# A change to a kernel

A Trainium2 kernel in raw Bass. Each change is traced through the code before it is run; then its result is given, and at the end why.

## The inputs

From the reference program:

~~~python
D_MODEL = 2048
BATCH = 1
SEQ = 512
DEPTH = 2
HEAD_DIM = 128
ROPE_DIM = HEAD_DIM // 4
ROPE_THETA = 500000.0
Q_BLOCK = 128
NSA_HEADS = 6
NSA_KV_HEADS = 2
NSA_GROUP = NSA_HEADS // NSA_KV_HEADS
CMP_LEN = 32
CMP_STRIDE = 16
SLC_LEN = 64
SLC_TOPK = 16
WINDOW = 512
FORCE_BONUS = 1.0e4
GDN_HEADS = 6
GDN_CONV = 4
GDN_CHUNK = 64
SB_HEADS = 4
NSA_W = NSA_HEADS * HEAD_DIM
KV_W = NSA_KV_HEADS * HEAD_DIM
GDN_W = GDN_HEADS * HEAD_DIM
SB_W = SB_HEADS * HEAD_DIM
MIX_W = NSA_W + GDN_W + SB_W
IN_SPLITS = (NSA_W, KV_W, KV_W, KV_W, KV_W, KV_W, KV_W, 3 * NSA_HEADS, NSA_W,
             3 * GDN_W, GDN_HEADS, GDN_HEADS, GDN_W,
             SB_W, SB_W, SB_W, SB_W)
IN_COLS = sum(IN_SPLITS)
DEEPNORM_ALPHA = (2 * DEPTH) ** 0.25
DEEPNORM_BETA = (8 * DEPTH) ** -0.25
LN_EPS = 1e-5
RMS_EPS = 1e-6
NEG_INF = -1e30
kernel_name = 'hybrid_nsa_gdn_stickbreak_trunk'
~~~

The reference program's inputs, by name, type and shape:

~~~text
x: float32 [1, 512, 2048]
c: float32 [1, 2048]
positions: int32 [1, 512]
w_mod: float32 [2, 2048, 6144]
b_mod: float32 [2, 6144]
w_in: float32 [2, 2048, 8222]
w_out: float32 [2, 2048, 2048]
ln_g: float32 [2, 2048]
ln_b: float32 [2, 2048]
cmp_pe_k: float32 [2, 32, 128]
cmp_pe_v: float32 [2, 32, 128]
cmp_w1_k: float32 [2, 4096, 128]
cmp_w2_k: float32 [2, 128, 128]
cmp_w1_v: float32 [2, 4096, 128]
cmp_w2_v: float32 [2, 128, 128]
gdn_conv_w: float32 [2, 4, 2304]
gdn_a_log: float32 [2, 6]
gdn_dt_bias: float32 [2, 6]
gdn_norm_g: float32 [2, 128]
~~~

## The kernel

This version passes the check below. Parts that the changes do not touch are left out, as marked.

~~~python
from contextlib import ExitStack
import numpy as np
import concourse.bass as bass
from concourse import mybir
F32 = mybir.dt.float32
F32R = mybir.dt.float32r
I32 = mybir.dt.int32
ALU = mybir.AluOpType
ACT = mybir.ActivationFunctionType
AX = mybir.AxisListType.X
P = 128
# ... lines 12 to 18 stand in the diff
N_CMP = (SEQ - CMP_LEN) // CMP_STRIDE + 1
SCALE = HD ** -0.5
ALPHA = (2 * DEPTH) ** 0.25
# ... lines 22 to 29 left out
KT = DM // P
TT = SEQ // P
# ... lines 32 to 34 left out
MIX_T = (NSA_W + GDN_W + SB_W) // P
SMALL_HALVES = 4
def mixed(tiles, m_each, m_first=0):
    items, m = [], m_first
    for i, t in enumerate(tiles):
        for half in range(2):
# ... lines 41 to 59 left out
LEVELS = (2, 4, 8, 16, 32)
def layout(has_next):
    group = len(group_items(has_next))
    at, n = {"group": SMALL_HALVES, "group_len": group}, SMALL_HALVES + KVH * group
# ... lines 64 to 80 left out
SMALL = {"w2": 2 * HD, "taps": TAPS * 18, "norm_g": 1, "pe": 2 * CMP_LEN,
         "dt_bias": GDN_H, "a_log": GDN_H, "ln_before": 2 * KT}
SMALL_AT, SMALL_W = {}, 0
for _name, _w in SMALL.items():
    SMALL_AT[_name] = (SMALL_W, _w)
    SMALL_W += _w
# ... lines 87 to 108 stand in the diff
    blocks["cmp_mul"] = seen.reshape(P, -1)
    rot = np.zeros((P, 2 * ROPE_HALF))
# ... lines 111 to 119 left out
    at, where = 0, {}
# ... lines 121 to 123 left out
    return np.concatenate([np.asarray(b, np.float32) for b in blocks.values()], 1), where
def build(nc, x, positions, c, b_mod, mod0, small_cols, stream, small, lns, const, out, where, layers=DEPTH):
    x_norm = nc.dram_tensor("x_norm", (TT, P, DM), F32, kind="Internal").ap()
    ctx = ExitStack()
    with ctx:
        def sb(name, shape, dt=F32):
            return ctx.enter_context(nc.sbuf_tensor(name, shape, dt))
        h_hi = sb("h_hi", [P, KT, SEQ], F32R)
        h_lo = sb("h_lo", [P, KT, SEQ], F32R)
        yT = sb("yT", [P, MIX_T, SEQ])
        ring = sb("ring", [P, NS, HALF])
        w_hi = sb("w_hi", [P, 2, HALF], F32R)
        w_lo = sb("w_lo", [P, 2, HALF], F32R)
        acc = sb("acc", [P, DM])
        cst = sb("cst", [P, const.shape[1]])
        rope_cs = sb("rope_cs", [2 * ROPE_HALF, 2, SEQ])
# ... lines 140 to 145 stand in the diff
        modT = sb("modT", [P, 2, KT])
        ident_r = sb("ident_r", [P, P], F32R)
        causal_r = sb("causal_r", [P, P], F32R)
        h_mod = sb("h_mod", [P, 2, KT])
# ... lines 150 to 155 left out
        tiny = sb("tiny", [P, 40])
# ... lines 157 to 161 left out
        def C(name, parts=P):
            at, n = where[name]
            return cst[0:parts, at:at + n]
# ... lines 165 to 169 left out
        taps, gnorm = small_part("taps"), small_part("norm_g")
        ident, ones = C("ident"), C("ones")
# ... lines 172 to 177 left out
        bank = [ctx.enter_context(nc.psum_tensor(f"bank{i}", [P, SEQ], F32)) for i in range(8)]
        PJ, SB_, TB, OB, MB = bank[0:2], bank[2:4], bank[4:6], bank[6], bank[7]
        XT = [bank[4], bank[5], bank[2], bank[3]]
        ODD = [bank[0], bank[1], bank[6], bank[7]]
        def A(i, parts=P):
            return arena[0:parts, i, :]
        def tiles(ap):
# ... lines 185 to 196 stand in the diff
        qT, szq, z_raw, z_tanh = [A(8), A(9)], [A(10), A(11)], A(12), A(13)
        v_raw = [A(14), A(15)]
# ... lines 199 to 202 left out
        semaphores = {}
        def S(name):
# ... lines 205 to 212 stand in the diff
                   "o_used": 8, "rec_vn": 1, "rec_state": 1, "gdn_lv_y": 1, "lb_ready": 1,
                   "sb_exp": 1, "sb_pv": 1}
# ... lines 215 to 218 left out
        def after(name, n):
            return n + CREDITS.get(name, 0)
# ... lines 221 to 223 left out
            S(name)
        block = ctx.enter_context(nc.Block())
# ... lines 226 to 234 stand in the diff
        sb_2_fill = spread(2 * KT, [1] * SB_STEPS)
        sb_3_fill = spread(KT, [1, 1, 1] + [0] * (SB_STEPS - 3))
# ... lines 237 to 260 left out
        def _(sp):
# ... lines 262 to 270 left out
            for l in range(layers):
# ... lines 272 to 278 left out
                def load(first, n):
                    with sp.Fori(0, n // NS) as n4:
                        for i in range(NS):
                            sp.wait_ge(S(f"raw_free{i}"), n4 + ((HALVES_AT[l] + first) // NS + 1))
# ... lines 283 to 287 left out
                if l < layers - 1:
                    sp.wait_ge(S("y_ready"), after("y_ready", l * 16 + NSA_H + GDN_H))
# ... lines 290 to 299 left out
        def _(pe):
            mm, tr = pe.matmul, pe.transpose
            def each_tile(dst, lhs, rhs):
                for t in range(TT):
# ... lines 304 to 313 stand in the diff
                    at = slice(t * P, (t + 1) * P)
                    last = tr(dst[:, at], src[:, at], ident)
                return last
            def column_tile(tile, split, b, k0, k1):
                for k in range(k0, k1):
                    half, i = divmod(k, KT // 2)
                    if k == 0:
                        pe.wait_ge(S("p_copied"), tile)
                    if i == 0 or k == k0:
                        pe.wait_ge(S("split_ready"), split + half + 1)
# ... lines 324 to 342 left out
            for l in range(layers):
# ... lines 344 to 371 left out
                for t in range(TT):
                    last = mm(MB[:, t * 32:t * 32 + N_SMALL], A(16, N_SMALL)[:, t * P:(t + 1) * P],
                              ident[0:N_SMALL, 0:N_SMALL], start=True, stop=True)
                last.then_inc(S("smallT_done"), 1)
# ... lines 376 to 382 stand in the diff
                        column_tile(l * LAYER_TILES + g * GROUP_TILES + tile,
                                    split_of_group(l, g) + 2 * tile, tile % 2, k0, k1)
# ... lines 385 to 430 left out
                    for r in range(GROUP):
                        H = G * GROUP + r
                        q = qT[r % 2]
                        for s in range(NSA_STEPS):
# ... lines 435 to 463 left out
                            if s == 2:
                                pe.wait_ge(S("cmp_pT_ready"), H + 1)
                                pe.wait_ge(S("y_ready"), after("y_ready", l * 16 + g * GROUP + r))
# ... lines 467 to 484 left out
                                last.then_inc(S("pv_done"), 1)
                    if l < DEPTH - 1:
# ... lines 487 to 504 stand in the diff
                    for s in range(GDN_STEPS):
# ... lines 506 to 512 stand in the diff
                            transposes(TB[0], A(0)).then_inc(S("gdn_kT"), 1)
                        if s == 1:
# ... lines 515 to 520 stand in the diff
                            transposes(MB, A(17)).then_inc(S("gdn_iT"), 1)
# ... lines 522 to 581 stand in the diff
                        if fill is sb_3_fill:
                            for i, k0, k1 in parts(fill, s):
# ... lines 584 to 586 left out
                        if s == 0:
                            pe.wait_ge(S("y_ready"), after("y_ready", l * 16 + NSA_H + GDN_H + h))
                            pe.wait_ge(S("p_copied"), after("p_copied", tile_of_lot(l, GDN_H + h) + 3))
                            transposes(MB, raw[:, 2, TAPS - 1:]).then_inc(S("sb_vT"), 1)
# ... lines 591 to 655 left out
        def _(act):
            def fn(*args, **kw):
                made = act.activation(*args, **kw)
                act.drain()
                return made
# ... lines 661 to 666 left out
            def copy_ended(l, h, fill, s):
                for i in ended(fill, s):
                    copy_lot(l, h + (1 if i < LOT - 1 else 2), (i + 1) % LOT)
# ... lines 670 to 680 left out
            for l in range(layers):
                for k in range(KT):
                    if k % 2 == 0 or k == 1:
                        act.wait_ge(S("h_even"), l * (KT // 2) + k // 2 + 1)
                    if k % 2:
# ... lines 686 to 688 left out
                        fn(A(16 + k % 4), XT[k % 4][:, :], ACT.Identity, scale=h_mod[:, 0, k:k + 1],
                           bias=h_mod[:, 1, k:k + 1]).then_inc(S("h_odd"), 1)
# ... lines 691 to 714 left out
                with act.Fori(0, KVH) as g:
# ... lines 716 to 747 left out
                    for r in range(GROUP):
                        H = G * GROUP + r
                        for s in range(NSA_STEPS):
# ... lines 751 to 759 left out
                            if s == 0:
                                act.wait_ge(S("cmp_scored2"), H + 1)
                                fn(cmp_s, cmp_s, ACT.Exp).then_inc(S("cmp_exp"), 1)
                            if 1 <= s <= 8:
# ... lines 764 to 766 left out
                                fn(prob[u % 2][:, 0:w], SB_[(u + 1) % 2][:, 0:w], ACT.Exp, scale=SCALE,
                                   bias=tiny[:, u:u + 1], accum_out=tiny[:, 8 + u:9 + u]).then_inc(S("exp_done"), 1)
                            if 2 <= s <= 9:
# ... lines 770 to 773 left out
                                fn(probT[u % 2][:, 0:w], TB[(u + 1) % 2][:, 0:w], ACT.Copy)\
                                    .then_inc(S("pt_ready"), 1)
# ... lines 776 to 859 stand in the diff
                    for s in range(SB_STEPS):
                        if not last:
                            copy_ended(l, h + GDN_H, fill, s)
                        elif ended(fill, s):
                            copy_lot(l, N_LOTS - 1, LOT - 1)
                        if s == 0:
                            act.wait_ge(S("y_ready"), after("y_ready", l * 16 + NSA_H + GDN_H + h))
                        if s == (3 if last else 0):
                            fn(A(4), raw[:, 3, TAPS - 1:], ACT.Tanh, scale=0.5).then_inc(S("sb_ztanh"), 1)
                        if s < TT:
# ... lines 870 to 874 left out
                            fn(e, e, ACT.Ln, bias=1.0).then_inc(S("sb_ln"), 1)
                        if 1 <= s <= TT:
# ... lines 877 to 879 left out
                            fn(A(16 - s % 2)[:, 0:w], A(13 + (s - 1) % 2)[:, 0:w], ACT.Exp).then_inc(S("sb_exp"), 1)
                        if last and s >= 3:
                            for k in range((s - 3) * 5, (s - 2) * 5):
                                fn(h_hi[:, k, :], yT[:, k, :], ACT.Copy).then_inc(S("y_hi"), 1)
# ... lines 884 to 906 left out
                fn(tiny[:, 20:24], tiny[:, 16:20], ACT.Exp, scale=-0.5).then_inc(S("rstd_ready"), 1)
                act.wait_ge(S("nmr_ready"), l + 1)
                for t in range(2 if l < layers - 1 else 1):
                    fn(xres[:, t, :], xres[:, t, :], ACT.Identity, scale=tiny[:, 20 + t:21 + t],
                       bias=tiny[:, 36 + t:37 + t]).then_inc(S("norm_act"), 1)
# ... lines 912 to 918 left out
        @block.gpsimd
        def _(pool):
# ... lines 921 to 927 stand in the diff
            pool.wait_ge(S("const_in"), 48)
            two_pi = 2 * np.pi
            c1 = 6.28125
            c2 = float(np.float32(two_pi - c1))
# ... lines 932 to 934 left out
            def ts(*args):
                pool.tensor_scalar(*args)
                pool.drain()
            pool.tensor_copy(n, pos.bitcast(I32))
            pool.drain()
            ts(angle, n, C("misc", 32)[:, 0:1], None, M)
            for i, phase in enumerate((np.pi / 2, 0.0)):
# ... lines 942 to 945 left out
                for step, c_ in enumerate((c1, c2, c3)):
                    ts(part, n, -c_, None, M)
                    pool.tensor_tensor(r, part, angle if step == 0 else r, Ad)
                    pool.drain()
# ... lines 950 to 992 left out
        def _(dve):
            def drained(op):
                def run(*args, **kw):
                    made = op(*args, **kw)
# ... lines 997 to 999 left out
            tt, ts, stt, cp, reduce, reciprocal, bn_stats, bn_aggr, fill = map(drained, (
                dve.tensor_tensor, dve.tensor_scalar, dve.scalar_tensor_tensor, dve.tensor_copy,
                dve.tensor_reduce, dve.reciprocal, dve.bn_stats, dve.bn_aggr, dve.memset))
            M, Ad, Su, Mx = ALU.mult, ALU.add, ALU.subtract, ALU.max
# ... lines 1004 to 1036 left out
            for l in range(layers):
# ... lines 1038 to 1081 left out
                with dve.Fori(0, KVH) as g:
# ... lines 1083 to 1107 left out
                    first = CMP_LEN - 1
# ... lines 1109 to 1116 left out
                    for r in range(GROUP):
# ... lines 1118 to 1155 left out
                        stt(yT[:, bass.ds(g * GROUP + r, 1), :].rearrange("p a n -> p (a n)"), OB[:, :], 0.5,
                            szq[r % 2], M, M).then_inc(S("y_ready"), 1)
# ... lines 1158 to 1163 left out
                per_token = lambda i: over(coef_h[:, i, :].unsqueeze(2), BIG)
                conv_heads = taps.rearrange("p (k h) -> p k h", h=GDN_H)
                def conv(h, src, dst, part, first, end):
                    if first == 0:
                        dve.wait_ge(S("p_copied"), after("p_copied", tile_of_lot(l, h) + src + 1))
                    for k in range(first, end):
                        tap, x_ = conv_h[:, k, part:part + 1], raw[:, src, k:k + SEQ]
                        if k == 0:
                            ts(A(dst), x_, tap, None, M)
                        else:
                            stt(A(dst), x_, tap, A(dst), M, Ad)
                    if end == TAPS:
                        sync().then_inc(S("gdn_conv"), 1)
# ... lines 1177 to 1251 stand in the diff
                            tt(tiles(A(9)), tiles(TB[0][:, :]), per_token(5), M)
# ... lines 1253 to 1289 stand in the diff
                def stick(h, kind, items, first_k, more=0):
                    last = kind == "sb_3"
                    B = l * SB_H + h
                    for i in range(2):
                        dve.wait_ge(S("p_copied"), after("p_copied", tile_of_lot(l, GDN_H + h) + i + 1))
                        ts(A(i), raw[:, i, TAPS - 1:], (1.0, SCALE)[i], None, M).then_inc(S(f"raw_used{i}"), 1)
                    sync().then_inc(S("sb_qk"), 1)
                    dve.wait_ge(S("sb_vT"), B + 1)
                    cp(A(2), MB[:, :]).then_inc(S("sb_v"), 1)
                    dve.sem_inc(S("raw_used2"), 1)
                    def silu_of_z():
                        dve.wait_ge(S("sb_ztanh"), B + 1)
                        stt(A(3), A(4), 1.0, raw[:, 3, TAPS - 1:], Ad, M).then_inc(S("raw_used3"), 1)
# ... lines 1303 to 1386 left out
def weight_stream(w_mod, w_in, w1_k, w1_v, w_out):
# ... lines 1388 to 1394 left out
    def part(l, first, items, k_first=0):
        for item in items:
            loads.append(lot_tile(l, first + item[1])[item[2]] if item[0] == "C"
                         else mod_half(l, 2, item[1] + 2 * k_first))
    for l in range(DEPTH):
        for g in range(KVH):
            tiles = [halves(columns(w_in, start, g)[l]) for start in (C_KC, C_VC, C_KS, C_VS, C_KW, C_VW)]
# ... lines 1402 to 1423 left out
def small_weights(w2_k, w2_v, conv_w, norm_g, pe_k, pe_v, dt_bias, a_log, ln_g, ln_b):
    taps = conv_w.reshape(DEPTH, TAPS * 18, P).swapaxes(1, 2)
    rows = [np.broadcast_to(v[:, None, :], (DEPTH, P, GDN_H)) for v in (dt_bias, a_log)]
    before = [np.roll(v, 1, 0).reshape(DEPTH, KT, P).swapaxes(1, 2) for v in (ln_g, ln_b)]
# ... lines 1428 to 1432 left out
def kernel(x, c, positions, w_mod, b_mod, w_in, w_out, ln_g, ln_b, cmp_pe_k, cmp_pe_v, cmp_w1_k,
# ... lines 1434 to 1449 left out
    args = [nc.dram_tensor(n, a.shape, mybir.dt.from_np(a.dtype), kind="ExternalInput").ap()
# ... lines 1451 to 1455 left out
~~~

## The check

Each version is built for the chip and then run in the instruction-level simulator with its race detector on. The run must end, and the outputs must be finite and agree with the reference within bounds. A version can fail by a data race, a semaphore race, a deadlock, NaN or inf, wrong values, a read of memory that it has not written, or a refusal by the build. The simulator fills memory that was never written with NaN and refuses most reads of bytes that still belong to an earlier tile.

## Change 1, to the kernel above

~~~diff
--- before.py
+++ after.py
@@ -12,7 +12,7 @@
 DEPTH, SEQ, DM, HD = 2, 512, 2048, 128
 ROPE_HALF, ROPE_THETA = 16, 500000.0
 KVH, GROUP, CMP_LEN, CMP_STRIDE = 2, 3, 32, 16
-GDN_H, TAPS, CHUNK = 6, 4, 64
+GDN_H, TAPS, CHUNK, HALF_C = 6, 4, 128, 64
 SB_H = 4
 NSA_H = KVH * GROUP
 NSA_W, KV_W, GDN_W, SB_W = 6 * HD, 2 * HD, 6 * HD, 4 * HD
@@ -87,22 +87,20 @@
 def constants():
     r = np.arange(P)
     row, col = r[:, None], r[None, :]
-    same = row // CHUNK == col // CHUNK
     blocks = {
         "ident": (row == col),
         "ones": np.ones((P, P)),
         "after": (row > col),
         "causal": np.where(col <= row, 0.0, NEG),
         "past": (row < col),
-        "cumul": same & (row <= col),
-        "chunk": same,
-        "incl": same & (row >= col),
-        "ident_c": (row % CHUNK == col[:, :CHUNK]),
-        "merge1_c": (row % CHUNK // 2 == col[:, :CHUNK] // 2) & (row % 2 == 1) & (col[:, :CHUNK] % 2 == 0),
+        "cumul": (row <= col),
+        "incl": (row >= col),
+        "ident_c": (row % HALF_C == col[:, :HALF_C]),
+        "merge1_c": (row % HALF_C // 2 == col[:, :HALF_C] // 2) & (row % 2 == 1) & (col[:, :HALF_C] % 2 == 0),
     }
     for m in (1,) + LEVELS:
         lower = (row // (2 * m) == col // (2 * m)) & (row % (2 * m) >= m) & (col % (2 * m) < m)
-        blocks[f"mergeT{m}"] = lower.T
+        blocks[f"mergeT{m}"] = np.tile(lower.T[:HALF_C, :HALF_C], (2, 1))
     t = np.arange(TT)[None, :, None] * P + r[:, None, None]
     seen = (np.arange(N_CMP) * CMP_STRIDE + CMP_LEN - 1)[None, None, :] <= t
     blocks["cmp_add"] = np.where(seen, 0.0, NEG).reshape(P, -1)
@@ -140,6 +138,8 @@
         raw = sb("raw", [P, LOT, TAPS - 1 + SEQ])
         arena = sb("arena", [P, 20, SEQ])
         state = sb("state", [P, HD])
+        inv_T = sb("inv_T", [P, SEQ])
+        last_CT = sb("last_CT", [HALF_C, TT * HALF_C])
         vnew = sb("vnew", [P, 2, HD])
         sm_all = sb("sm_all", [P, SMALL_W])
         cact = sb("cact", [P, 2, KT])
@@ -185,12 +185,16 @@
             return ap.rearrange("p (t n) -> p t n", t=TT)
         def over(ap, shape):
             return ap.broadcast_to(shape)
-        BIG, NARROW = (P, TT, P), (P, TT, CHUNK)
+        BIG, NARROW, LOWER = (P, TT, P), (P, TT, HALF_C), (HALF_C, TT, HALF_C)
+        NW = TT * HALF_C
+        TOP, LOW = slice(0, HALF_C), slice(HALF_C, P)
         def narrow(ap):
-            return ap[:, 0:TT * CHUNK].rearrange("p (t n) -> p t n", t=TT)
+            return ap[:, 0:NW].rearrange("p (t n) -> p t n", t=TT)
         def own(ap, half):
-            at = slice(half * CHUNK, (half + 1) * CHUNK)
+            at = (TOP, LOW)[half]
             return tiles(ap)[at, :, at]
+        def cross(ap):
+            return tiles(ap)[TOP, :, LOW]
         blocks_kv = [arena[:, 2 * i:2 * i + 2, :].rearrange("p a b -> p (a b)") for i in range(2)]
         prob, probT = [A(0), A(1)], [A(2), A(3)]
         kS, kW, vS, vW = A(4), A(5), A(6), A(7)
@@ -205,8 +209,12 @@
             if name not in semaphores:
                 semaphores[name] = ctx.enter_context(nc.semaphore(name))
             return semaphores[name]
-        lv_buf = A(11)[:, TT * CHUNK:]
-        lv_n = narrow(lv_buf)
+        inv_both = A(11)
+        inv_n, invT_n = narrow(A(11)), narrow(A(11)[:, NW:])
+        lT_n = narrow(A(12))
+        masked = [narrow(A(14)), narrow(A(14)[:, NW:])]
+        lv_n = narrow(A(17))
+        lastT = last_CT[:, :].rearrange("p (t n) -> p t n", t=TT)
         hid_tanh = A(16, N_CMP)[:, 0:2 * HD].rearrange("p (a n) -> p a n", a=2)
         CREDITS = {"mod_used": NS, "split_used": 2, "p_copied": 1, "rot_used": 1, "exp_done": 1,
                    "pt_ready": 1, "pv_done": 1, "y_ready": 1, "sz_ready": 1,
@@ -226,9 +234,10 @@
         def spread(n, weights):
             at = [round(n * sum(weights[:s]) / sum(weights)) for s in range(len(weights) + 1)]
             return [b - a for a, b in zip(at, at[1:])]
-        REC = 3 + 2 * len(LEVELS) + 1
-        GDN_STEPS = REC + 2 * (SEQ // CHUNK) + 1
-        gdn_weights = [3] * 3 + [1.2] * (REC - 3) + [1] * (GDN_STEPS - REC)
+        N_LEVELS = len(LEVELS) + 1
+        REC = 3 + 2 * N_LEVELS + 1
+        GDN_STEPS = REC + 2 * TT + 1
+        gdn_weights = [3] * 3 + [1.1] * (REC - 3) + [1.3] * (GDN_STEPS - REC)
         gdn_fill = spread(LOT * KT, gdn_weights)
         SB_STEPS = TT + 2
         sb_fill = spread(LOT * KT, [1, 1, 1, 1, 1.3, 1.3])
@@ -304,10 +313,10 @@
                     at = slice(t * P, (t + 1) * P)
                     last = mm(dst[:, at], lhs[:, at], rhs[:, at], start=True, stop=True)
                 return last
-            def each_narrow(dst, lhs, rhs):
+            def each_block(dst, lhs, rhs):
                 for t in range(TT):
-                    last = mm(narrow(dst)[:, t, :], lhs[:, t * P:(t + 1) * P], narrow(rhs)[:, t, :],
-                              start=True, stop=True)
+                    for rows in (TOP, LOW):
+                        last = mm(dst[rows, t, :], lhs[rows, t, :], rhs[rows, t, :], start=True, stop=True)
                 return last
             def transposes(dst, src):
                 for t in range(TT):
@@ -376,7 +385,7 @@
                 pe.wait_ge(S("g_ready"), l + 1)
                 g_all = coef[:, 0, :, :].rearrange("p t h -> p (t h)")
                 mm(SB_[0][:, 0:24], C("cumul"), g_all, start=True, stop=True)
-                mm(SB_[0][:, 24:48], C("chunk"), g_all, start=True, stop=True).then_inc(S("gc_done"), 1)
+                mm(SB_[0][:, 24:48], ones, g_all, start=True, stop=True).then_inc(S("gc_done"), 1)
                 with pe.Fori(0, KVH) as g:
                     G = l * KVH + g
                     def load_tile(tile, k0=0, k1=KT):
@@ -487,18 +496,20 @@
                         reduce_mod(acc, g + (sums_before[l] + 1))
                 def front(h, part):
                     F = l * GDN_H + h
-                    if part == 2:
+                    if part == "norm_k":
                         pe.wait_ge(S("gdn_sq"), F * 2 + 1)
                         mm(MB[:, :], ones, A(2), start=True, stop=True).then_inc(S("gdn_norm"), 1)
-                    if part == 5:
+                    if part == "norm_q":
                         pe.wait_ge(S("gdn_sq"), F * 2 + 2)
                         pe.wait_ge(S("gdn_rsqrt"), F * 2 + 1)
                         mm(MB[:, :], ones, A(3), start=True, stop=True).then_inc(S("gdn_norm"), 1)
-                    if part == 7:
+                    if part == "decay":
                         pe.wait_ge(S("gdn_gsel"), F + 1)
-                        pe.wait_ge(S("gdn_rsqrt"), F * 2 + 2)
-                        mm(MB[:, :], ones, A(12), start=True, stop=True).then_inc(S("gdn_gcb"), 1)
-                def delta(h, pipelined):
+                        mm(SB_[1][:, :], ones, A(12), start=True, stop=True).then_inc(S("gdn_gcb"), 1)
+                def tail(h):
+                    pe.wait_ge(S("gdn_osq"), l * GDN_H + h + 1)
+                    mm(SB_[1][:, :], ones, A(13), start=True, stop=True).then_inc(S("gdn_no"), 1)
+                def delta(h, first, last):
                     D = l * GDN_H + h
                     def ready(name):
                         pe.wait_ge(S(name), D + 1)
@@ -506,7 +517,7 @@
                         lot_products(l, h, gdn_fill, s)
                         if s == 0:
                             ready("gdn_k")
-                            pe.wait_ge(S("rec_state"), after("rec_state", D * 9))
+                            pe.wait_ge(S("rec_state"), after("rec_state", D * 5))
                             each_tile(TB[1], A(0), A(0)).then_inc(S("gdn_kk"), 1)
                             ready("gdn_q")
                             each_tile(SB_[0], A(7), A(0)).then_inc(S("gdn_qk"), 1)
@@ -515,6 +526,8 @@
                             ready("gdn_egb")
                             ready("gdn_lower")
                             transposes(MB, A(3)).then_inc(S("gdn_lT"), 1)
+                            if not first:
+                                tail(h - 1)
                         if s == 2:
                             ready("gdn_lT_copied")
                             ready("gdn_intra")
@@ -522,60 +535,63 @@
                         for v in range(len(LEVELS)):
                             if s == 3 + 2 * v:
                                 pe.wait_ge(S("gdn_ct"), D * 5 + v + 1)
-                                pe.wait_ge(S("gdn_T"), D * 5 + v + 1)
-                                each_narrow(TB[1], A(15 - v % 2), A(11)).then_inc(S("gdn_CT"), 1)
+                                pe.wait_ge(S("gdn_T"), D * 6 + v + 1)
+                                each_block(narrow(TB[1]), masked[v % 2], inv_n).then_inc(S("gdn_CT"), 1)
                             if s == 4 + 2 * v:
-                                if v == 0:
+                                pe.wait_ge(S("gdn_lv"), D * 6 + v + 1)
+                                each_block(narrow(SB_[0]), invT_n, lv_n)
+                                each_block(narrow(SB_[0][:, NW:]), lv_n, invT_n).then_inc(S("gdn_TCT"), 1)
+                                if v == 1:
                                     pe.wait_ge(S("y_ready"), after("y_ready", l * 16 + NSA_H + h))
-                                if v < len(LEVELS) - 1:
-                                    pe.wait_ge(S("gdn_lv_n"), D * 4 + v + 1)
-                                    each_narrow(SB_[0], A(13), lv_buf).then_inc(S("gdn_TCTn"), 1)
-                                pe.wait_ge(S("gdn_lv_y"), after("gdn_lv_y", D * 5 + v + 1))
-                                each_tile(SB_[1], A(17), A(13)).then_inc(S("gdn_TCT"), 1)
-                                if v == 1:
                                     ready("gdn_v")
                                     transposes(OB, A(10)).then_inc(S("gdn_vT"), 1)
+                        if s == REC - 3:
+                            pe.wait_ge(S("gdn_T"), D * 6 + 6)
+                            for t in range(TT):
+                                made = mm(narrow(TB[1])[LOW, t, :], lastT[:, t, :], inv_n[TOP, t, :], start=True, stop=True)
+                            made.then_inc(S("gdn_CT"), 1)
+                        if s == REC - 2:
+                            pe.wait_ge(S("gdn_lv"), D * 6 + 6)
+                            pe.wait_ge(S("gdn_Tt"), D * 2 + 1)
+                            for t in range(TT):
+                                made = mm(narrow(SB_[0])[TOP, t, :], lv_n[LOW, t, :], own(inv_T, 1)[:, t, :],
+                                          start=True, stop=True)
+                            made.then_inc(S("gdn_TCT"), 1)
                         if s == REC - 1:
-                            pe.wait_ge(S("gdn_T"), D * 5 + 5)
-                            ready("gdn_Tt")
-                            each_tile(TB[0], A(1), A(13)).then_inc(S("gdn_w"), 1)
+                            pe.wait_ge(S("gdn_Tt"), D * 2 + 2)
+                            each_tile(TB[0], A(1), inv_T).then_inc(S("gdn_w"), 1)
                         if REC <= s < GDN_STEPS - 1:
                             i, second = (s - REC) // 2, (s - REC) % 2
-                            t, half = i // 2, i % 2
-                            at = slice(i * CHUNK, (i + 1) * CHUNK)
-                            rows = slice(half * CHUNK, (half + 1) * CHUNK)
+                            at = slice(i * P, (i + 1) * P)
                             if not second:
+                                mm(SB_[0][:, 0:HD], inv_T[:, at], A(8)[:, at], start=True, stop=False)
                                 if i == 0:
                                     ready("gdn_w_copied")
                                     ready("gdn_qh")
                                     ready("gdn_i_copied")
-                                pe.wait_ge(S("rec_state"), after("rec_state", D * 9 + i + 1))
-                                mm(SB_[half][rows, 0:HD], A(13)[:, at], A(8)[:, t * P:(t + 1) * P],
-                                   start=True, stop=False)
-                                mm(SB_[half][rows, 0:HD], A(18)[:, at], state[:, :],
+                                pe.wait_ge(S("rec_state"), after("rec_state", D * 5 + i + 1))
+                                mm(SB_[0][:, 0:HD], A(18)[:, at], state[:, :],
                                    start=False, stop=True).then_inc(S("rec_v"), 1)
                                 mm(OB[:, at], state[:, :], A(6)[:, at], start=True, stop=False)
-                                if pipelined:
-                                    front(h + 1, i)
+                                if not last:
+                                    front(h + 1, ("norm_k", "decay", "norm_q", None)[i])
                             else:
-                                pe.wait_ge(S("rec_vn"), after("rec_vn", D * 8 + i + 1))
-                                mm(TB[half][:, 0:HD], A(9)[:, t * P:(t + 1) * P], vnew[:, half, :],
+                                pe.wait_ge(S("rec_vn"), after("rec_vn", D * 4 + i + 1))
+                                mm(TB[i % 2][:, 0:HD], A(9)[:, at], vnew[:, i % 2, :],
                                    start=True, stop=True).then_inc(S("rec_kv"), 1)
-                                last = mm(OB[:, at], vnew[:, half, :], A(16)[:, at], start=False, stop=True)
-                                if i == SEQ // CHUNK - 1:
-                                    last.then_inc(S("gdn_o"), 1)
-                        if s == GDN_STEPS - 1:
-                            ready("gdn_osq")
-                            mm(SB_[1][:, :], ones, A(14), start=True, stop=True).then_inc(S("gdn_no"), 1)
+                                made = mm(OB[:, at], vnew[:, i % 2, :], A(16)[:, at], start=False, stop=True)
+                                if i == TT - 1:
+                                    made.then_inc(S("gdn_o"), 1)
+                        if s == GDN_STEPS - 1 and last:
+                            tail(h)
                 pe.wait_ge(S("y_ready"), after("y_ready", l * 16 + NSA_H))
                 if l < DEPTH - 1:
                     pe.wait_ge(S("mod_copied"), 2 * l + 4)
-                for part, k in ((2, 0), (5, 6), (7, 12)):
+                for part, k in (("norm_k", 0), ("decay", 6), ("norm_q", 12)):
                     column_tile(tile_of_lot(l, 1), split_of_lot(l, 1), 0, k, min(k + 6, KT))
                     front(0, part)
-                with pe.Fori(0, GDN_H - 1) as h:
-                    delta(h, True)
-                delta(GDN_H - 1, False)
+                for h in range(GDN_H):
+                    delta(h, h == 0, h == GDN_H - 1)
                 def stick(h, fill):
                     B = l * SB_H + h
                     for s in range(SB_STEPS):
@@ -776,84 +792,85 @@
                 start_sums(sums_before[l] + (3 if l < DEPTH - 1 else 1), acc[0:1, :], l, 2)
                 def front(h, part):
                     F = l * GDN_H + h
-                    if part == -1:
+                    if part == "tanh_k":
                         act.wait_ge(S("gdn_conv"), F * 3 + 1)
                         fn(A(2), A(0), ACT.Tanh, scale=0.5).then_inc(S("gdn_tanh"), 1)
-                    if part == 1:
+                    if part == "tanh_q":
+                        act.wait_ge(S("gdn_conv"), F * 3 + 2)
+                        fn(A(3), A(7), ACT.Tanh, scale=0.5).then_inc(S("gdn_tanh"), 1)
+                    if part == "square_k":
                         act.wait_ge(S("gdn_silu"), F * 2 + 1)
                         fn(A(2), A(0), ACT.Square).then_inc(S("gdn_sq"), 1)
-                    if part == 2:
-                        act.wait_ge(S("gdn_conv"), F * 3 + 2)
-                        fn(A(3), A(7), ACT.Tanh, scale=0.5).then_inc(S("gdn_tanh"), 1)
-                    if part == 3:
+                    if part == "square_q":
                         act.wait_ge(S("gdn_silu"), F * 2 + 2)
                         fn(A(3), A(7), ACT.Square).then_inc(S("gdn_sq"), 1)
+                    if part == "norm_k":
+                        act.preload_act_table_set("natural_log_exp_and_others")
                         act.wait_ge(S("gdn_norm"), F * 2 + 1)
                         fn(A(2), MB[:, :], ACT.Ln, scale=0.25, bias=tiny[:, 32:33])
                         fn(A(2), A(2), ACT.Exp, scale=-0.5, bias=tiny[:, 34:35]).then_inc(S("gdn_rsqrt"), 1)
-                    if part == 5:
+                    if part == "norm_q":
                         act.wait_ge(S("gdn_norm"), F * 2 + 2)
                         fn(A(3), MB[:, :], ACT.Ln, scale=0.25, bias=tiny[:, 32:33])
                         fn(A(3), A(3), ACT.Exp, scale=-0.5, bias=tiny[:, 35:36]).then_inc(S("gdn_rsqrt"), 1)
-                    if part == 8:
+                    if part == "decay":
                         act.wait_ge(S("gdn_d"), F + 1)
                         fn(A(5), A(5), ACT.Exp, scale=-1.0).then_inc(S("gdn_decay"), 1)
-                def delta(h, pipelined):
+                def tail(h):
+                    act.wait_ge(S("gdn_no"), l * GDN_H + h + 1)
+                    fn(A(15), SB_[1][:, :], ACT.Ln, scale=1.0 / HD, bias=tiny[:, 32:33])
+                    fn(A(15), A(15), ACT.Exp, scale=-0.5, bias=tiny[:, 34:35]).then_inc(S("gdn_ro"), 1)
+                def delta(h, first, last):
                     D = l * GDN_H + h
                     def ready(name):
                         act.wait_ge(S(name), D + 1)
                     for s in range(GDN_STEPS):
-                        if s < GDN_STEPS - 1:
-                            copy_ended(l, h, gdn_fill, s)
+                        copy_ended(l, h, gdn_fill, s)
                         if s == 0:
                             ready("gdn_gcb")
-                            act.wait_ge(S("rec_state"), after("rec_state", D * 9))
-                            fn(A(4), MB[:, :], ACT.Exp).then_inc(S("gdn_egb"), 1)
+                            act.wait_ge(S("rec_state"), after("rec_state", D * 5))
+                            fn(A(4), SB_[1][:, :], ACT.Exp).then_inc(S("gdn_egb"), 1)
                         if s == 1:
                             ready("gdn_lT")
-                            fn(A(12), MB[:, :], ACT.Copy).then_inc(S("gdn_lT_copied"), 1)
+                            for half in range(2):
+                                fn(lT_n[(TOP, LOW)[half]], own(MB, half), ACT.Copy)
+                            fn(lastT, cross(MB), ACT.Copy).then_inc(S("gdn_lT_copied"), 1)
+                            if not first:
+                                tail(h - 1)
                         if s == 2:
                             ready("gdn_iT")
                             fn(A(16), MB[:, :], ACT.Copy).then_inc(S("gdn_i_copied"), 1)
                             act.wait_ge(S("gdn_conv"), D * 3 + 3)
                             fn(A(5), A(10), ACT.Tanh, scale=0.5).then_inc(S("gdn_vtanh"), 1)
                             fn(A(18), raw[:, 3, TAPS - 1:], ACT.Tanh, scale=0.5).then_inc(S("gdn_ztanh"), 1)
-                        for v in range(len(LEVELS)):
+                        for v in range(N_LEVELS):
                             if s == 3 + 2 * v:
-                                act.wait_ge(S("gdn_CT"), D * 5 + v + 1)
-                                if v < len(LEVELS) - 1:
-                                    fn(lv_n, narrow(TB[1]), ACT.Copy).then_inc(S("gdn_lv_n"), 1)
-                                for half in range(2):
-                                    rows = slice(half * CHUNK, (half + 1) * CHUNK)
-                                    act.activation(own(A(17), half), narrow(TB[1])[rows], ACT.Copy)
-                                act.drain().then_inc(S("gdn_lv_y"), 1)
-                                if v == len(LEVELS) - 1 and pipelined:
-                                    front(h + 1, -1)
+                                act.wait_ge(S("gdn_CT"), D * 6 + v + 1)
+                                rows = slice(0, P) if v < N_LEVELS - 1 else LOW
+                                fn(lv_n[rows], narrow(TB[1])[rows], ACT.Copy).then_inc(S("gdn_lv"), 1)
+                                if v >= N_LEVELS - 2 and not last:
+                                    front(h + 1, ("tanh_k", "tanh_q")[v - (N_LEVELS - 2)])
                         if s == REC - 1:
                             ready("gdn_w")
                             fn(A(18), TB[0][:, :], ACT.Copy, scale=-1.0).then_inc(S("gdn_w_copied"), 1)
+                            if not last:
+                                front(h + 1, "square_k")
                         if REC <= s < GDN_STEPS - 1 and (s - REC) % 2 == 0:
                             i = (s - REC) // 2
-                            rows = slice(i % 2 * CHUNK, (i % 2 + 1) * CHUNK)
-                            act.wait_ge(S("rec_v"), D * 8 + i + 1)
-                            fn(vnew[rows, i % 2, :], SB_[i % 2][rows, 0:HD], ACT.Copy).then_inc(S("rec_vn"), 1)
-                            if pipelined:
-                                front(h + 1, i)
+                            act.wait_ge(S("rec_v"), D * 4 + i + 1)
+                            fn(vnew[:, i % 2, :], SB_[0][:, 0:HD], ACT.Copy).then_inc(S("rec_vn"), 1)
+                            if not last:
+                                front(h + 1, ("norm_k", "square_q", "norm_q", "decay")[i])
                         if s == GDN_STEPS - 1:
                             ready("gdn_o")
-                            fn(A(14), OB[:, :], ACT.Square).then_inc(S("gdn_osq"), 1)
-                            if pipelined:
-                                front(h + 1, 8)
-                            ready("gdn_no")
-                            fn(A(15), SB_[1][:, :], ACT.Ln, scale=1.0 / HD, bias=tiny[:, 32:33])
-                            fn(A(15), A(15), ACT.Exp, scale=-0.5, bias=tiny[:, 34:35]).then_inc(S("gdn_ro"), 1)
-                            copy_ended(l, h, gdn_fill, s)
-                for part in range(-1, 9):
+                            fn(A(13), OB[:, :], ACT.Square).then_inc(S("gdn_osq"), 1)
+                            if last:
+                                tail(h)
+                for part in ("tanh_k", "tanh_q", "square_k", "norm_k", "square_q", "norm_q", "decay"):
                     front(0, part)
                 copy_lot(l, 1, 0)
-                with act.Fori(0, GDN_H - 1) as h:
-                    delta(h, True)
-                delta(GDN_H - 1, False)
+                for h in range(GDN_H):
+                    delta(h, h == 0, h == GDN_H - 1)
                 def stick(h, fill):
                     B = l * SB_H + h
                     last = fill is sb_3_fill
@@ -921,7 +938,7 @@
             for name, n in CREDITS.items():
                 pool.sem_inc(S(name), n)
             pool.memset(raw[:, :, 0:TAPS - 1], 0.0)
-            pool.memset(vnew[:, :, :], 0.0)
+            pool.memset(inv_T[:, :], 0.0)
             for i, v in enumerate((RMS_EPS, LN_EPS, float(np.log(0.5)), float(np.log(0.5 * SCALE)))):
                 pool.memset(tiny[:, 32 + i:33 + i], v)
             pool.drain().then_inc(S("pool_ready"), 1)
@@ -1177,75 +1194,79 @@
                         dve.sem_inc(S(f"raw_used{src}"), 1)
                 def front(h, part):
                     F = l * GDN_H + h
-                    if part == -3:
-                        one_head = slice(h, h + 1) if isinstance(h, int) else bass.ds(h, 1)
+                    if part == "conv_k0":
+                        one_head = slice(h, h + 1)
                         cp(coef_h[:, :, :], coef[:, :, :, one_head].rearrange("p a t h -> p (a t) h").rearrange(
                             "p (a t) h -> p a (t h)", t=TT))
                         cp(conv_h[:, :, :].rearrange("p t x -> p (t x)"),
                            conv_heads[:, :, one_head].rearrange("p k h -> p (k h)"))
                         conv(h, 0, 0, 1, 0, 2)
-                    if part == -2:
+                    if part == "conv_k1":
                         conv(h, 0, 0, 1, 2, TAPS)
-                    if part == -1:
+                    if part == "conv_q0":
                         conv(h, 1, 7, 0, 0, 2)
-                    if part == 0:
+                    if part == "conv_q1":
+                        conv(h, 1, 7, 0, 2, TAPS)
+                        tt(tiles(A(12)), over(C("cumul").unsqueeze(1), BIG), per_token(0), M).then_inc(S("gdn_gsel"), 1)
+                    if part == "silu_k":
                         dve.wait_ge(S("gdn_tanh"), F * 2 + 1)
                         stt(A(0), A(2), 1.0, A(0), Ad, M).then_inc(S("gdn_silu"), 1)
-                        conv(h, 1, 7, 0, 2, 3)
-                    if part == 1:
-                        conv(h, 1, 7, 0, 3, TAPS)
-                        tt(tiles(A(12)), over(C("cumul").unsqueeze(1), BIG), per_token(0), M).then_inc(S("gdn_gsel"), 1)
-                    if part == 2:
+                    if part == "silu_q":
                         dve.wait_ge(S("gdn_tanh"), F * 2 + 2)
                         stt(A(7), A(3), 1.0, A(7), Ad, M).then_inc(S("gdn_silu"), 1)
                         conv(h, 2, 10, 2, 0, 1)
-                    if part == 3:
-                        conv(h, 2, 10, 2, 1, 3)
-                    if part == 4:
-                        conv(h, 2, 10, 2, 3, TAPS)
+                    if part == "conv_v":
+                        conv(h, 2, 10, 2, 1, TAPS)
                         dve.wait_ge(S("gdn_rsqrt"), F * 2 + 1)
                         tt(A(0), A(0), A(2), M).then_inc(S("gdn_k"), 1)
-                    if part == 6:
+                    if part == "decay":
+                        dve.wait_ge(S("gdn_gcb"), F + 1)
+                        tt(tiles(A(5)), tiles(SB_[1][:, :]), per_token(3), Su)
+                        ts(A(5), A(5), 0.0, None, Mx).then_inc(S("gdn_d"), 1)
+                    if part == "scale_q":
                         dve.wait_ge(S("gdn_rsqrt"), F * 2 + 2)
                         tt(A(7), A(7), A(3), M).then_inc(S("gdn_q"), 1)
-                    if part == 7:
-                        dve.wait_ge(S("gdn_gcb"), F + 1)
-                        tt(tiles(A(5)), tiles(MB[:, :]), per_token(3), Su)
-                        ts(A(5), A(5), 0.0, None, Mx).then_inc(S("gdn_d"), 1)
-                def delta(h, pipelined):
+                        dve.wait_ge(S("gdn_decay"), F + 1)
+                        tt(tiles(A(2)), tiles(A(5)), per_token(1), M)
+                        tt(tiles(A(17)), tiles(A(5)), over(C("incl").unsqueeze(1), BIG), M)
+                def tail(h):
+                    dve.wait_ge(S("gdn_ro"), l * GDN_H + h + 1)
+                    tt(A(13), OB[:, :], A(15), M)
+                    stt(yT[:, h + NSA_H, :], A(13), gnorm, A(19), M, M).then_inc(S("y_ready"), 1)
+                def delta(h, first, last):
                     D = l * GDN_H + h
                     def ready(name):
                         dve.wait_ge(S(name), D + 1)
                     def mask(v):
                         m = ((1,) + LEVELS)[v]
-                        return tt(tiles(A(14 + v % 2)), tiles(A(12)), over(C(f"mergeT{m}").unsqueeze(1), BIG), M)
+                        return tt(masked[(v + 1) % 2], lT_n, over(C(f"mergeT{m}").unsqueeze(1), NARROW), M)
                     fill(state[:, :], 0.0)
                     sync().then_inc(S("rec_state"), 1)
-                    ready("gdn_decay")
-                    tt(tiles(A(2)), tiles(A(5)), per_token(1), M)
                     ready("gdn_kk")
                     tt(A(3), TB[1][:, :], A(2), M).then_inc(S("gdn_lower"), 1)
-                    tt(tiles(A(17)), tiles(A(5)), over(C("incl").unsqueeze(1), BIG), M)
+                    for half in range(2):
+                        rows = (TOP, LOW)[half]
+                        dve.tensor_tensor(inv_n[rows], own(A(3), half),
+                                          over(C("merge1_c")[rows].unsqueeze(1), LOWER), M)
+                    sync()
+                    tt(inv_n, over(C("ident_c").unsqueeze(1), NARROW), inv_n, Su)
                     ready("gdn_qk")
                     tt(A(17), SB_[0][:, :], A(17), M).then_inc(S("gdn_intra"), 1)
-                    T = narrow(A(11))
-                    for half in range(2):
-                        rows = slice(half * CHUNK, (half + 1) * CHUNK)
-                        dve.tensor_tensor(T[rows], own(A(3), half),
-                                          over(C("merge1_c")[rows].unsqueeze(1), (CHUNK, TT, CHUNK)), M)
-                    sync()
-                    tt(T, over(C("ident_c").unsqueeze(1), NARROW), T, Su)
                     ready("gdn_lT_copied")
                     mask(1).then_inc(S("gdn_ct"), 1)
                     mask(0)
-                    tt(tiles(A(13)), over(ident.unsqueeze(1), BIG), tiles(A(14)), Su)
+                    tt(invT_n, over(C("ident_c").unsqueeze(1), NARROW), masked[1], Su)
                     sync().then_inc(S("gdn_T"), 1)
-                    for v in range(len(LEVELS)):
+                    for v in range(N_LEVELS):
                         if v < len(LEVELS) - 1:
                             mask(v + 2).then_inc(S("gdn_ct"), 1)
                         if v == 0:
                             ready("gdn_vtanh")
                             stt(A(10), A(5), 1.0, A(10), Ad, M).then_inc(S("gdn_v"), 1)
+                            ready("gdn_egb")
+                            tt(A(6), A(7), A(4), M).then_inc(S("gdn_qh"), 1)
+                            if not first:
+                                tail(h - 1)
                         if v == 1:
                             ready("gdn_kT")
                             tt(tiles(A(1)), tiles(TB[0][:, :]), per_token(4), M)
@@ -1253,37 +1274,37 @@
                         if v == 2:
                             ready("gdn_vT")
                             tt(tiles(A(8)), tiles(OB[:, :]), per_token(2), M)
-                        if v == 3:
-                            ready("gdn_egb")
-                            tt(A(6), A(7), A(4), M).then_inc(S("gdn_qh"), 1)
                         if v == 4:
                             ready("gdn_ztanh")
                             stt(A(19), A(18), 1.0, raw[:, 3, TAPS - 1:], Ad, M).then_inc(S("raw_used3"), 1)
-                        if v >= 2 and pipelined:
-                            front(h + 1, v - 5)
+                        if not last:
+                            for part in ((), (), ("conv_k0",), ("conv_k1", "conv_q0"), ("conv_q1",), ("silu_k",))[v]:
+                                front(h + 1, part)
+                        dve.wait_ge(S("gdn_TCT"), D * 6 + v + 1)
                         if v < len(LEVELS) - 1:
-                            dve.wait_ge(S("gdn_TCTn"), D * 4 + v + 1)
-                            tt(T, T, narrow(SB_[0]), Su)
-                        dve.wait_ge(S("gdn_TCT"), D * 5 + v + 1)
-                        tt(A(13), A(13), SB_[1][:, :], Su)
-                        sync().then_inc(S("gdn_T" if v < len(LEVELS) - 1 else "gdn_Tt"), 1)
-                    for i in range(SEQ // CHUNK):
-                        dve.wait_ge(S("rec_kv"), D * 8 + i + 1)
-                        end = (i + 1) * CHUNK - 1
+                            tt(inv_both, inv_both, SB_[0][:, :], Su)
+                            sync().then_inc(S("gdn_T"), 1)
+                        elif v == len(LEVELS) - 1:
+                            tt(inv_n, inv_n, narrow(SB_[0]), Su).then_inc(S("gdn_T"), 1)
+                            for half in range(2):
+                                rows = (TOP, LOW)[half]
+                                dve.tensor_tensor(own(inv_T, half), invT_n[rows], narrow(SB_[0][:, NW:])[rows], Su)
+                            sync().then_inc(S("gdn_Tt"), 1)
+                        else:
+                            ts(cross(inv_T), narrow(SB_[0])[TOP], -1.0, None, M).then_inc(S("gdn_Tt"), 1)
+                    for i in range(TT):
+                        dve.wait_ge(S("rec_kv"), D * 4 + i + 1)
+                        end = (i + 1) * P - 1
                         stt(state[:, :], state[:, :], A(4)[:, end:end + 1], TB[i % 2][:, 0:HD], M, Ad)\
                             .then_inc(S("rec_state"), 1)
-                        if pipelined:
-                            front(h + 1, i)
-                    ready("gdn_ro")
-                    tt(A(14), OB[:, :], A(15), M)
-                    yt = yT[:, bass.ds(h + NSA_H, 1), :].rearrange("p a n -> p (a n)") if pipelined else \
-                        yT[:, h + NSA_H, :]
-                    stt(yt, A(14), gnorm, A(19), M, M).then_inc(S("y_ready"), 1)
-                for part in range(-3, 8):
+                        if not last:
+                            front(h + 1, ("silu_q", "conv_v", "decay", "scale_q")[i])
+                    if last:
+                        tail(h)
+                for part in ("conv_k0", "conv_k1", "conv_q0", "conv_q1", "silu_k", "silu_q", "conv_v", "decay", "scale_q"):
                     front(0, part)
-                with dve.Fori(0, GDN_H - 1) as h:
-                    delta(h, True)
-                delta(GDN_H - 1, False)
+                for h in range(GDN_H):
+                    delta(h, h == 0, h == GDN_H - 1)
                 def split_y(k):
                     dve.wait_ge(S("y_hi"), l * MIX_T + k + 1)
                     tt(h_lo[:, k, :], yT[:, k, :], h_hi[:, k, :].bitcast(F32), Su).then_inc(S("y_split"), 1)
~~~

### Trace

1. Hunks in order.
- Constants: CHUNK 128, HALF_C 64; "chunk" goes, "cumul"/"incl" span 128, mergeT* become 64 wide.
- Buffers: inv_T and last_CT are added. A(11) holds inv and its transpose, A(12) lT_n, A(14) two masks, A(17) lv_n.
- Steps: N_LEVELS = 6, REC = 3+12+1 = 16, GDN_STEPS = 16+8+1 = 25, new gdn_weights.
- PE: each_block on 64x64 blocks, level 6 at s=13/14, four recurrence trips on SB_[0], decay in SB_[1], tail(h-1) at s=1, tail(h) at s=24 for the last head.
- ACT: same regrouping. `copy_ended` now runs at the head of every step, s=24 included.
- Pool: memset of vnew becomes memset of inv_T.
- DVE: masks, six levels, four state trips, tail(h-1) at v=0 or at the end for the last head. Fori becomes range.

2. Block algebra. mask(1) fills masked[0] and mask(0) fills masked[1]. Level v reads masked[v%2], and mask(v+2) fills masked[(v+1)%2]. At v=1 the DVE rewrites masked[0]. Has PE finished with it? DVE passed `gdn_TCT` D*6+1, which follows the CT matmuls in PE order, and MATMULs complete in order. Closed.

3. Last level. lastT holds L21 transposed on partitions 0-63, and the matmul with inv_n[TOP] gives L21·T11 on LOW. At s=14, lv_n[LOW] and own(inv_T,1) both sit on partitions 64-127, and the result is (T22·L21·T11) transposed on TOP. `ts(cross(inv_T), ..., -1.0 ...)` supplies the sign. The lower-left of inv_T is zero from pool's memset. vnew is now written over all 128 partitions before PE reads it, so its lost memset leaves nothing unwritten.

4. Counts per head. gdn_T: 1 + 4 + 1 = 6, and s=13 waits D*6+6. gdn_lv, gdn_CT and gdn_TCT: 6 each. gdn_Tt: 2, waited as D*2+1 and D*2+2. rec_state: 1+4 = 5; rec_v, rec_vn and rec_kv: 4. All agree with the waits.

5. PSUM. Do TOP and LOW of each_block share bank × quadrant? Outputs are partitions 0-63 and 64-127, and the Trainium skill's PSUM page measures the row-tile collision within one bank × quadrant. Its quoted tiling guide is broader (different row tiles must not access one bank at the same time), so some risk remains, though not a measured fault. SB_[1]: PE decay(h+1) at i=1 follows rec_vn, which ACT raises after its tail read. PE tail(h-1) at s=1 follows `ready("gdn_egb")`. The DVE decay read at i=2 precedes the last rec_state that ACT awaits at s=0. Ordered.

6. Arena. A(12): gsel for h+1 is written at v=4, and the last read of lT_n is mask(5) at v=3 on the same drained engine. A(17): scale_q at i=3 comes after TCT 6. A(13): DVE's tail write follows gdn_ro, hence PE's read. OB: vT at s=6 waits y_ready with h heads finished, so DVE's tail read is over. A(18): ACT's rewrite at s=15 waits gdn_w, behind Tt 2, behind DVE v=4. These close.

7. Fill and copies. Weights total 9 + 14.3 + 11.7 = 35.0 for LOT*KT = 64 units. Cumulative units: 16 after s=2 (item 0 ends), 33 after s=10 (item 1), 50 after s=18 (item 2), 62 after s=23, 64 after s=24 (item 3). `copy_ended` calls `copy_lot(l, h + (1 if i < LOT - 1 else 2), (i + 1) % LOT)`, so delta(h) copies tiles 1, 2, 3 of lot h+1 and, at s=24, tile 0 of lot h+2.

8. Is each raw slot free at its copy? raw has one slot per tile. h=0, s=2: raw[1] of lot 1 needs conv_q of lot 0, done before delta(0). s=10: raw[2] needs conv_v of lot 0, done. s=18: raw[3] needs raw_used3 from v=4, done. s=24: raw[0] of lot 2 needs conv_k of lot 1, done at v=3. Middle head h=4, s=24: lot 6 tile 0 needs conv_k of lot 5, done at v=3. All free.

9. Last trip, h=5, s=24: lot 7, tile 0, goes into raw[:, 0], where lot 6 tile 0 (stick head 0) lies. Who reads that? In DVE's `stick`: `ts(A(i), raw[:, i, TAPS - 1:], ...).then_inc(S(f"raw_used{i}"), 1)`. No delta front touches lot 6, since `if not last` bars front(6). So this reader runs only after delta(5), including `if last: tail(h)`.

10. DVE's tail(5) begins `dve.wait_ge(S("gdn_ro"), ...)`. gdn_ro comes from ACT's tail(5), placed under `if s == GDN_STEPS - 1:` after `ready("gdn_o")` and the Square. In the new text `copy_ended(l, h, gdn_fill, s)` stands before all of that. The removed text held it back (`if s < GDN_STEPS - 1:`) and ran it after the gdn_ro increment, when DVE could go on to stick.

11. The cycle: ACT at s=24 waits in copy_lot for raw_used0 of lot 6. DVE would raise it in stick(0) but waits for gdn_ro. ACT would raise gdn_ro after the copy. PE is stuck as well, because its tail(5) waits for gdn_osq from the Square behind the copy. The body of copy_lot (lines 661-666) is left out. The printed raw_used increments on every consumer imply its wait on the slot. Without it, the copy would overwrite raw[:, 0] before DVE's read: wrong values.

12. Could raw_used0 be satisfied early? Lots 0-5 each add one in conv, and lot 6 adds only in stick. A credit does not meet it early: `after` adds the same number to the waited value. The wait stays unmet.

13. Remaining places. `own(MB, half)` calls rearrange on a tensor without `[:, :]`; no printed line shows a refusal. The growth is small (inv_T 2 KiB, last_CT 1 KiB, offset by narrower constants). Head 0's front order on ACT, PE and DVE runs without a cycle.

14. Weighing. The inverse, counts and slots hold. The fault is ACT's early copy in the last GDN head of layer 0, where on every schedule ACT, DVE and PE wait on each other. Wrong values are the weaker alternative, only if the unseen helper lacks its wait. The forecast is a deadlock.

Verdict before the run: it deadlocks (chance of passing: 6 in 100).

### Result

The version deadlocked.

~~~text
DeadlockException: Deadlock detected!
simulate(): machine quiescent with 11 timeline(s) still parked — deadlock:
  Core 0: ACT waits for DVE, DVE waits for ACT.
  The program has branches, so an instruction said to be still to come may never run.
  Core 0: ACT is stuck at I-12743 (EventSemaphore, just before kernel.py:674): raw_used0 (Sem120) is 7 and must be >= 8. DVE I-17731 (TensorScalarPtr, kernel.py:1013) would add 1, but comes 7 instructions after I-17714, where DVE is stuck; 11 more instructions would add to it.
  Core 0: DVE is stuck at I-17714 (TensorTensor, kernel.py:1013): gdn_ro (Sem240) is 5 and must be >= 6. ACT I-12752 (Activation, kernel.py:674) would add 1, but comes 9 instructions after I-12743, where ACT is stuck; 6 more instructions would add to it.
  Core 0: PL is stuck at I-15001 (TensorTensor, kernel.py:974): split_used (Sem101) is 112 and must be >= 113. PE I-4658 (Matmult, kernel.py:336) would add 1, but comes 28 instructions after I-4617, where PE is stuck; 173 more instructions would add to it.
  Core 0: PE is stuck at I-4617 (Matmult, kernel.py:511): gdn_osq (Sem203) is 5 and must be >= 6. ACT I-12747 (Activation, kernel.py:674) would add 1, but comes 3 instructions after I-12743, where ACT is stuck; 6 more instructions would add to it.
  Core 0: SP is stuck at I-20438 (FusedRegOps, just b
~~~

## Trying a fix

Steps 9 to 11 found this fault. ACT parks on raw_used0 (7, needs 8), DVE on gdn_ro and PE on gdn_osq (each 5, needs 6). The repair must put head 5's final copy behind tail(5). ACT's loop alone needs reordering. SP's line is cut off.

~~~diff
--- before.py
+++ after.py
@@ -826,5 +826,6 @@
                         act.wait_ge(S(name), D + 1)
                     for s in range(GDN_STEPS):
-                        copy_ended(l, h, gdn_fill, s)
+                        if s < GDN_STEPS - 1:
+                            copy_ended(l, h, gdn_fill, s)
                         if s == 0:
                             ready("gdn_gcb")
@@ -867,4 +868,5 @@
                             if last:
                                 tail(h)
+                            copy_ended(l, h, gdn_fill, s)
                 for part in ("tanh_k", "tanh_q", "square_k", "norm_k", "square_q", "norm_q", "decay"):
                     front(0, part)
~~~

ACT now raises gdn_osq and gdn_ro before head 5 waits for raw_used0, so PE and DVE finish tail(5) and DVE reaches stick. For earlier heads the copy only moves behind gdn_o, and PE's last fill products need no p_copied from it: their tile began before s=24. Counts and memory stay the same. The risk is a fault in the stick heads or layer 1, which the deadlock hid; head order and buffer reuse there look sound. Chance of passing: 86 in 100.

The patched version passed the check.

The run confirms that the reordered copy removes the cycle and that no second fault stops the check; it was not run on a chip. The patch cures the fault. It also moves the s=24 copy of heads 0 to 4 behind `ready("gdn_o")` and the Square, which the fault did not require, since DVE frees their slot at v=3 (step 8). The two hunks were tested only together.

## Why change 1 failed

The deciding rule is visible in the code and the message: an engine stops at an unmet wait, so whatever would release that wait must not stand behind it. Before the change, the guard `if s < GDN_STEPS - 1:` and a `copy_ended` after the gdn_ro increment kept the last copy out of the way.

A chip would hang too, as the waits cannot be satisfied; the Trainium skill's page "Debugging Trainium Hangs" names that as a usual cause (not run).

The trace in hindsight. The forecast of a deadlock was right. Steps 9 and 10 decided it, resting on step 7's count, which ends the last item at s=24.

Step 11 inferred the wait inside `copy_lot` from the printed increments, since its body is left out; the message confirms that wait. It also fits step 12: six increments and likely one credit, whose own entry is not printed.

Step 5 left the two row tiles of `each_block` in one bank as a doubt. The patched version keeps that code and passes, so the simulator accepts it; that shows nothing about a chip.

To carry over. When a slot-refilling copy moves ahead of other work on the same engine, check every trip, above all the last, and find who frees that slot. Check whether that reader first needs, directly or through other engines, an increment now standing behind the copy.
